# A change to a kernel

A Trainium2 kernel in raw Bass. Each change is traced through the code before it is run; then its result is given, and at the end why.

## The inputs

From the reference program:

~~~python
D_MODEL = 1024
BATCH = 1
SEQ = 256
DEPTH = 2
HEAD_DIM = 64
ATT_WIDTH = D_MODEL // 2
ATT_HEADS = ATT_WIDTH // HEAD_DIM
SG_WIDTH = D_MODEL // 4
SG_GROUPS = 4
SG_GROUP_DIM = SG_WIDTH // SG_GROUPS
CONV_WIDTH = D_MODEL // 4
MIX_WIDTH = ATT_WIDTH + SG_WIDTH + CONV_WIDTH
Q_OFF = 0
K_OFF = Q_OFF + ATT_WIDTH
V_OFF = K_OFF + ATT_WIDTH
SGU_OFF = V_OFF + ATT_WIDTH
SGV_OFF = SGU_OFF + SG_WIDTH
CA_OFF = SGV_OFF + SG_WIDTH
CG_OFF = CA_OFF + CONV_WIDTH
IN_COLS = CG_OFF + CONV_WIDTH
MOBA_BLOCK = 256
MOBA_TOPK = 3
Q_CHUNK = 128
SG_CHUNK = 128
CONV_TAPS = 31
ROPE_THETA = 10000.0
N_EXPERTS = 16
N_EXPERT_GROUPS = 4
EXPERTS_PER_GROUP = N_EXPERTS // N_EXPERT_GROUPS
TOP_K = 2
D_EXPERT = D_MODEL // 2
LN_EPS = 1e-5
NEG = -1e30
DEEPNORM_ALPHA = (2.0 * DEPTH) ** 0.25
DEEPNORM_BETA = (8.0 * DEPTH) ** -0.25
kernel_name = "hymba_moba_gmlp_conformer_grouped_moe"
_drawn_inputs = setup_inputs
def setup_inputs(seed: int = 0) -> dict:
    key = jax.random.key(seed)
    ks = jax.random.split(key, 24)
    f32 = jnp.float32
    nrm = lambda k, shape, sc: jax.random.normal(k, shape, f32) * sc
    gain = lambda k, shape: 1.0 + 0.02 * jax.random.normal(k, shape, f32)
    return {
        "x": jax.random.normal(ks[0], (BATCH, SEQ, D_MODEL), f32),
        "ln_in_g": gain(ks[1], (D_MODEL,)),
        "ln_in_b": nrm(ks[2], (D_MODEL,), 0.02),
        "w_in": nrm(ks[3], (DEPTH, D_MODEL, IN_COLS), D_MODEL ** -0.5),
        "w_out": nrm(ks[4], (DEPTH, MIX_WIDTH, D_MODEL), MIX_WIDTH ** -0.5 * DEEPNORM_BETA),
        "sg_ln_g": gain(ks[5], (DEPTH, SG_WIDTH)),
        "sg_ln_b": nrm(ks[6], (DEPTH, SG_WIDTH), 0.02),
        "sg_w": nrm(ks[7], (DEPTH, SG_GROUPS, SG_CHUNK, SG_CHUNK), SG_CHUNK ** -0.5),
        "sg_b": gain(ks[8], (DEPTH, SG_GROUPS, SG_CHUNK)),
        "conv_w": nrm(ks[9], (DEPTH, CONV_TAPS, CONV_WIDTH), CONV_TAPS ** -0.5),
        "conv_b": nrm(ks[10], (DEPTH, CONV_WIDTH), 0.02),
        "conv_ln_g": gain(ks[11], (DEPTH, CONV_WIDTH)),
        "conv_ln_b": nrm(ks[12], (DEPTH, CONV_WIDTH), 0.02),
        "ln_mix_g": gain(ks[13], (DEPTH, D_MODEL)),
        "ln_mix_b": nrm(ks[14], (DEPTH, D_MODEL), 0.02),
        "w_router": nrm(ks[15], (D_MODEL, N_EXPERTS), D_MODEL ** -0.5),
        "router_bias": nrm(ks[16], (N_EXPERTS,), 0.01),
        "w_gate": nrm(ks[17], (DEPTH, N_EXPERTS, D_MODEL, D_EXPERT), D_MODEL ** -0.5),
        "w_up": nrm(ks[18], (DEPTH, N_EXPERTS, D_MODEL, D_EXPERT), D_MODEL ** -0.5),
        "w_down": nrm(ks[19], (DEPTH, N_EXPERTS, D_EXPERT, D_MODEL), D_EXPERT ** -0.5 * DEEPNORM_BETA),
        "ln_ffn_g": gain(ks[20], (DEPTH, D_MODEL)),
        "ln_ffn_b": nrm(ks[21], (DEPTH, D_MODEL), 0.02),
    }
def setup_inputs(seed=0):
    import zlib
    import numpy as np
    out = dict(_drawn_inputs(seed))
    spreads = {}
    factors = {'sg_ln_g': 14.596,
     'sg_ln_b': 17.202,
     'sg_b': 4.627,
     'conv_b': 3.012,
     'conv_ln_g': 4.413,
     'conv_ln_b': 8.0}
    for name, (base, spread) in spreads.items():
        noise = np.random.default_rng([zlib.crc32(name.encode()), seed]).standard_normal(out[name].shape)
        drawn = base * np.exp(spread * noise) if base else spread * noise
        out[name] = __import__('jax').numpy.asarray(drawn.astype(out[name].dtype))
    for name, factor in factors.items():
        out[name] = (out[name] * factor).astype(out[name].dtype)
    return out
~~~

## The kernel

This version passes the check below. Parts that the changes do not touch are left out, as marked.

~~~python
import math
from contextlib import ExitStack
import numpy as np
import concourse.bass as bass
from concourse import mybir
ALU = mybir.AluOpType
ACT = mybir.ActivationFunctionType
AX_X = mybir.AxisListType.X
AX_XY = mybir.AxisListType.XY
F32 = mybir.dt.float32
BF16 = mybir.dt.bfloat16
I32 = mybir.dt.int32
F32R = mybir.dt.float32r
P = 128
SEQ = 256
TB = SEQ // P
D = 1024
KC = D // P
DEPTH = 2
HD = 64
HEADS = 8
ATT = HEADS * HD
SG = 256
GROUPS = 4
CV = 256
CB = CV // P
TAPS = 31
PAD = TAPS - 1
EXPERTS = 16
EGROUPS = 4
PER_GROUP = EXPERTS // EGROUPS
DE = 512
FC = DE // P
PAIRS = EXPERTS // 2
SLOTS = 64
ROUNDS = SEQ // SLOTS
EPS = 1e-5
NEG = -1e30
ALPHA = (2.0 * DEPTH) ** 0.25
SCALE = HD ** -0.5
BANK = 512
STRIP = 32
UNIT = 4096
RING = 8
SLABS = 5 + 2
PAIR_UNITS = 6
LAYER_UNITS = SLABS + PAIR_UNITS * PAIRS
WHOLE = (1, 2, 3, 4, 5, 6)
SLAB_COLS = [2048, 0, 512, 1536, 1024]
GROUP = 4
TURNS = GROUP * PAIR_UNITS // RING
ITERS = PAIRS // GROUP
assert GROUP * PAIR_UNITS % RING == 0
KEEP_START, KEEP_MIX, KEEP_ROUTER, KEEP_SLOTS = 18, 6, 18, 6
TR_ACT, TR_DVE = 2 * TB, 2 * TB
T_COS, T_SIN, T_IOTA, T_TIE, T_ID, T_FOLD, T_BEFORE, T_MASK = 0, 64, 128, 192, 208, 336, 352, 480
T_COLS = T_MASK + 256
# ... lines 58 to 64 stand in the diff
    t = np.zeros((P, T_COLS), np.float32)
    half = HD // 2
    inv = (10000.0 ** (-np.arange(half, dtype=np.float64) / half)).astype(np.float32)
    ang = np.arange(SEQ, dtype=np.float32)[:, None] * inv[None, :]
    for b in range(TB):
        t[:, T_COS + b * half:T_COS + (b + 1) * half] = np.cos(ang[b * P:(b + 1) * P].astype(np.float64))
        t[:, T_SIN + b * half:T_SIN + (b + 1) * half] = np.sin(ang[b * P:(b + 1) * P].astype(np.float64))
    t[:, T_IOTA:T_IOTA + SLOTS] = 1 + np.arange(SLOTS)
    t[:, T_TIE:T_TIE + 16] = (np.arange(4)[None, :] < np.arange(4)[:, None]).reshape(-1)
    r = np.arange(P)
    t[:, T_ID:T_ID + P] = r[:, None] == r[None, :]
    t[:, T_FOLD:T_FOLD + EXPERTS] = r[:, None] % STRIP == np.arange(EXPERTS)[None, :]
    t[:, T_BEFORE:T_BEFORE + P] = r[:, None] < r[None, :]
    t[:, T_MASK + P:T_MASK + 2 * P] = np.where(r[None, :] > r[:, None], np.float32(NEG), np.float32(0))
    return t
def trunk(nc, x, ln_in_g, ln_in_b, w_in, w_out, sg_ln_g, sg_ln_b, sg_w, sg_b, conv_w, conv_b,
          conv_ln_g, conv_ln_b, ln_mix_g, ln_mix_b, w_router, router_bias, w_gate, w_up, w_down,
          ln_ffn_g, ln_ffn_b, table, out):
    with ExitStack() as ctx:
        def sb(name, shape, dt=F32):
            return ctx.enter_context(nc.sbuf_tensor(name, [P] + shape, dt))
        def sem(name):
            return ctx.enter_context(nc.semaphore(name))
        bank = [ctx.enter_context(nc.psum_tensor(f"bank{i}", [P, BANK], F32)) for i in range(8)]
        ring = sb("ring", [RING, UNIT])
        ring_at = nc.sbuf_base - 4 * RING * UNIT
        h = sb("h", [TB, D])
        acc = h
        mix = sb("mix", [TB, D])
        mix_at = nc.sbuf_base - 4 * TB * D
        normal = mix
        xT_area = sb("xT_area", [KC * SEQ])
        xT = xT_area[:, :].rearrange("p (c t) -> p c t", c=KC)
        xT_at = nc.sbuf_base - 4 * KC * SEQ
        area_a = sb("area_a", [3072])
        area_a_at = nc.sbuf_base - 4 * 3072
        area_b = sb("area_b", [3072])
        area_b_at = nc.sbuf_base - 4 * 3072
        uv = sb("uv", [TB, 2 * SG])
        uv_at = nc.sbuf_base - 4 * TB * 2 * SG
        piece_area = sb("piece_area", [2 * TB * D - TB * 2 * SG])
        v_rows = mix[:, :, 0:ATT]
        glu = sb("glu", [CB, PAD + SEQ])
        conv = mix[:, 0, 0:CB * SEQ].rearrange("p (c t) -> p c t", c=CB)
        ln_par = sb("ln_par", [2, D])
# ... lines 110 to 123 left out
        mask_bf = sb("mask_bf", [2 * P], BF16)
        half_neg = sb("half_neg", [1])
        stats = sb("stats", [TB, 2, 6])
        mv = sb("mv", [TB, 2])
        n_ln = TB + DEPTH * LN_TILES
        var_eps = sb("var_eps", [n_ln])
        rstd = sb("rstd", [n_ln])
        row_max = sb("row_max", [TB, HEADS])
        neg_max = sb("neg_max", [TB, HEADS])
        row_sum = sb("row_sum", [TB, HEADS])
        row_inv = sb("row_inv", [TB, HEADS])
        gsum = sb("gsum", [3, TB * EGROUPS])
        mask_row = sb("mask_row", [TB, EXPERTS], BF16)
        wsum = sb("wsum", [2, TB])
        fullest = sb("fullest", [DEPTH], I32)
        slot = sb("slot", [TB, EXPERTS])
        gate = sb("gate", [TB, EXPERTS])
        slot_gate = sb("slot_gate", [2])
        qk_rows = area_a[:, 0:2048].rearrange("p (b n) -> p b n", b=TB)
        prob0 = area_a[:, 0:1024].rearrange("p (h k) -> p h k", h=HEADS)
        prob1 = area_a[:, 1024:3072].rearrange("p (h k) -> p h k", h=HEADS)
        part_logits = area_a[:, 2560:2816].rearrange("p (b t) -> p b t", b=TB)
        conv_sig = area_a[:, 2048:2560].rearrange("p (c t) -> p c t", c=CB)
        by_cos = [area_b[:, i * 1024:i * 1024 + 512] for i in range(2)]
        by_sin = [area_b[:, i * 1024 + 512:i * 1024 + 1024] for i in range(2)]
        qkT = area_b[:, 0:2048].rearrange("p (i c t) -> p i c t", i=2, c=HEADS // 2)
        probT = area_b[:, :].rearrange("p (g n) -> p g n", g=6)
        pick_w = area_b[:, 0:256].rearrange("p (b s) -> p b s", b=TB)
        silu = area_b[:, 512:1024]
        hid = area_b[:, 1024:1536]
        hidT = area_b[:, 1536:2048].rearrange("p (c s) -> p c s", c=FC)
        unread = area_b[:, 2464:2720]
        sgw_rows = area_a[:, 0:1024].rearrange("p (n s) -> p n s", n=DEPTH * GROUPS)
        taps_rows = area_a[0:DEPTH * TAPS + DEPTH, 1024:1280]
        sgb_rows = area_a[0:DEPTH * GROUPS, 1280:1408]
        orders = area_b[:, 0:3 * P]
        cmp = area_b[:, 2048:2048 + 2 * TB * EXPERTS * PER_GROUP].rearrange("p (i n) -> p i n", i=2)
        rt_e, score, biased, rank, sel = (
            area_b[:, 2304 + 32 * i:2336 + 32 * i].rearrange("p (b e) -> p b e", b=TB) for i in range(5))
        x_hi = nc.alloc_sbuf_tensor_at("x_hi", [P, KC, SEQ], F32R, offset=xT_at)
        x_lo = nc.alloc_sbuf_tensor_at("x_lo", [P, KC, SEQ], F32R, offset=area_b_at)
        w_split = [nc.alloc_sbuf_tensor_at(f"w_split{i}", [P, 2, BANK], F32R,
                                           offset=area_a_at + i * 4096 if i < 3 else area_b_at + 8192)
                   for i in range(SPLITS)]
        xi_hi = nc.alloc_sbuf_tensor_at("xi_hi", [P, KC, SEQ], F32R, offset=uv_at)
# ... lines 169 to 175 stand in the diff
        back = nc.alloc_sbuf_tensor_at("back", [P, TB, P], F32R, offset=area_b_at + 1024)
        n_hi = nc.alloc_sbuf_tensor_at("n_hi", [P, TB, D], F32R, offset=uv_at)
        n_lo = nc.alloc_sbuf_tensor_at("n_lo", [P, TB, D], F32R, offset=uv_at + 4 * TB * D)
        y_hi = nc.alloc_sbuf_tensor_at("y_hi", [P, D], F32R, offset=mix_at)
        y_lo = nc.alloc_sbuf_tensor_at("y_lo", [P, D], F32R, offset=mix_at + 4 * D)
        ident = tab[:, T_ID:T_ID + P]
        iota = tab[:, T_IOTA:T_IOTA + SLOTS]
        fold = tab[:, T_FOLD:T_FOLD + EXPERTS]
        tie = tab[:, T_TIE:T_TIE + 16].rearrange("p (i j) -> p i j", i=4)
        x_in = [sem(f"x_in{b}") for b in range(TB)]
        table_in = sem("table_in")
        setup_in = sem("setup_in")
        small_in = sem("small_in")
        par_in = sem("par_in")
        col_par_in = sem("col_par_in")
        out_done = sem("out_done")
        landed = [sem(f"landed{i}") for i in range(RING)]
        first_half_in = sem("first_half_in")
        used = sem("used")
        casts = sem("casts")
        pool_const = sem("pool_const")
        sgw_masked = sem("sgw_masked")
        setup_pe = sem("setup_pe")
        setup_copied = sem("setup_copied")
        norm_ready = sem("norm_ready")
        h_ready = sem("h_ready")
        result_ready = sem("result_ready")
        ln_var = sem("ln_var")
        ln_rstd = sem("ln_rstd")
        tr_pe = sem("tr_pe")
        tr_act = sem("tr_act")
        tr_dve = sem("tr_dve")
        sig_ready = sem("sig_ready")
        gain_step = sem("gain_step")
        gelu_ready = sem("gelu_ready")
        sgv_ready = sem("sgv_ready")
        conv_step = sem("conv_step")
        glu_ready = sem("glu_ready")
        convT_pe = sem("convT_pe")
        spatial_pe = sem("spatial_pe")
        conv_ln_done = sem("conv_ln_done")
        conv_out = sem("conv_out")
        sg_out = sem("sg_out")
        rot_products = sem("rot_products")
        rot_done = sem("rot_done")
        v0_pe = sem("v0_pe")
        v_ready = sem("v_ready")
# ... lines 223 to 257 left out
        class Pass:
            def __init__(self, name, used_sem, landed_sems, unit0, used0, pair0, rounds):
# ... lines 260 to 265 left out
                self.used = used_sem
# ... lines 267 to 273 left out
        for l in range(DEPTH):
            m = Pass("main", used, landed, l * LAYER_UNITS + SLABS, l * LAYER_UNITS + SLABS, l * PAIRS, 1)
            m.s = main_sems
            more_used = sem(f"more{l}_used")
            more_landed = [sem(f"more{l}_landed{i}") for i in range(RING)]
            o = Pass("more", more_used, more_landed, l * LAYER_UNITS + SLABS, RING, 0, ROUNDS - 1)
            o.s = moe_sems(f"more{l}")
            passes.append((m, o))
        def unit_at(n):
            return ring[:, n % RING, :]
        def wait_unit(pe, n):
            pe.wait_ge(landed[n % RING], 16 * (n // RING + 1))
# ... lines 286 to 289 left out
        def _(sp):
# ... lines 291 to 313 left out
            def load_slab(l, i, n):
                if n >= RING:
                    sp.wait_ge(used, n - RING + 1)
# ... lines 317 to 326 left out
                else:
                    sp.dma_start(dst, src).then_inc(landed[n % RING], 16)
            def load_pairs(l, ps, pairs, rnd, it):
                for j in range(pairs):
                    first = it * (2 * GROUP) + 2 * j
                    for u in range(PAIR_UNITS):
                        k = PAIR_UNITS * j + u
                        turn = rnd * (ITERS * GROUP * PAIR_UNITS) + it * (GROUP * PAIR_UNITS)
                        sp.wait_ge(ps.used, turn + (ps.used0 + k - RING + 1))
                        at = (ps.unit0 + k) % RING
# ... lines 337 to 352 left out
            for l in range(DEPTH):
                main, more = passes[l]
                for i in range(SLABS):
                    load_slab(l, i, l * LAYER_UNITS + i)
# ... lines 357 to 367 left out
                with sp.If(n > SLOTS):
                    sp.wait_ge(used, (l + 1) * LAYER_UNITS)
                    sp.sem_inc(more.used, RING)
# ... lines 371 to 373 left out
                    sp.wait_ge(more.used, RING + (ROUNDS - 1) * PAIRS * PAIR_UNITS)
# ... lines 375 to 379 left out
        def _(pe):
# ... lines 381 to 397 left out
            def turn(src, b):
                for half in range(2):
                    dst = bank[2 * b + half]
                    for c in range(4):
                        mm = pe.transpose(dst[:, c * P:(c + 1) * P], src[:, b, 4 * half + c::KC], ident)
                    mm.then_inc(tr_pe, 1)
            def shift_strips():
                for n in range(DEPTH):
                    for c in range(KC):
                        q = c % 4 * STRIP
                        mm = pe.matmul(bank[5][q:q + STRIP, n:n + 1], w_rt[:, c, :], col_par[:, 2 * n + 1, 1, c:c + 1],
                                       start=c < 4, stop=c >= 4)
                mm.then_inc(shift_pe, 1)
            def wait_xT(l, stage, b):
                pe.wait_ge(tr_act, TR_ACT * l + TB * (stage // 2) + b + 1)
                pe.wait_ge(tr_dve, TR_DVE * l + TB * (stage // 2) + b + 1)
            def block_slab(n, b, dst):
                wait_unit(pe, n)
                w = unit_at(n).rearrange("p (c n) -> p c n", c=KC)
                for c in range(KC):
                    mm = pe.matmul(dst[:, :], xT[:, c, b * P:(b + 1) * P], w[:, c, :],
                                   start=c == 0, stop=c == KC - 1)
                if b == TB - 1:
                    mm.then_inc(used, 1)
                return mm
            def product(l, i, b):
                n, k0 = i // KC, i % KC
                if k0 % 4 == 0:
                    pe.wait_ge(x_lo_ready, 2 * TB * l + TB * (k0 // 4) + b + 1)
                pe.wait_ge(w_lo_ready, 2 * KC * l + i + 1)
                w = w_split[i % SPLITS]
                for k, (x, part) in enumerate(((x_hi, 0), (x_hi, 1), (x_lo, 0))):
                    mm = pe.matmul(bank[4 + 2 * b + n][:, :], x[:, k0, b * P:(b + 1) * P], w[:, part, :],
                                   start=k0 == 0 and k == 0, stop=k0 == KC - 1 and k == 2)
                    if k0 == KC - 1 and b == 0 and k == 0:
                        mm.then_inc(used, 1)
                if b == TB - 1:
                    mm.then_inc(chunk_used, 1)
                return mm
            def in_product(l, i, b):
                n, c = i // KC, i % KC
                if i == 0:
                    pe.wait_ge(xi_hi_ready, TB * l + b + 1)
                    pe.wait_ge(xi_lo_ready, TB * l + b + 1)
                if b == 0:
# ... lines 443 to 457 stand in the diff
                groups_before = rnd * ITERS + it
                def nth(name, j, k=1, per=1):
                    pe.wait_ge(s[name], pairs_before * per + ((ps.pair0 + j) * per + k))
                def nth_group(name, g, k, per):
                    pe.wait_ge(s[name], groups_before * per + ((ps.pair0 // GROUP + g) * per + k))
                def landed_unit(k):
                    at = (ps.unit0 + k) % RING
                    turns = rnd * (ITERS * TURNS * 16) + it * (TURNS * 16)
                    pe.wait_ge(ps.landed[at], turns + 16 * ((ps.load0 + k) // RING + 1))
                    return ring[:, at, :]
                def gather(g, chunks):
                    for c in chunks:
                        if c >= 2:
                            nth_group("xe", g, c - 1, KC)
                        elif c == 0 and g:
                            nth("back", GROUP * g - 1)
                            nth("slot_gate", GROUP * g - 1)
                        for b in range(TB):
                            if c == 0:
                                nth_group("pick", g, b + 1, TB)
                            for part in (n_hi, n_lo):
                                mm = pe.matmul(bank[c % 2][:, :], part[:, b, c::KC], pick[:, b, :],
                                               start=b == 0 and part is n_hi, stop=b == TB - 1 and part is n_lo)
                        mm.then_inc(s["gathered"], 1)
                def turn_pick(j):
                    nth("pick_w", j)
                    for b in range(TB):
                        mm = pe.transpose(bank[j % 2][:, b * P:(b + 1) * P], pick_w[:, b, :], ident)
                    mm.then_inc(s["pick_t"], 1)
                def gate_up(j):
                    g, at = j // GROUP, (j % GROUP) * P
                    if ps.main and j in WHOLE:
                        for m in range(2):
                            w = [landed_unit(PAIR_UNITS * j + 2 * m + e) for e in range(2)]
                            for k in range(KC):
                                if j % GROUP == 0 and m == 0:
                                    if k == 4:
                                        gather(g, range(4, KC))
                                    nth_group("xe", g, k + 1, KC)
                                for e in range(2):
                                    mm = pe.matmul(bank[2 + m][e * SLOTS:(e + 1) * SLOTS, :],
                                                   xe[:, k, at + e * SLOTS:at + (e + 1) * SLOTS],
                                                   w[e][:, k * DE:(k + 1) * DE], start=k == 0, stop=k == KC - 1)
                                    if k == KC - 1:
                                        mm.then_inc(ps.used, 1)
                        return
                    for u in range(4):
# ... lines 505 to 515 left out
                        mm.then_inc(ps.used, 1)
# ... lines 517 to 521 left out
                def down(j):
                    nth("hidT", j)
                    if ps.main and j in WHOLE:
                        w = [landed_unit(PAIR_UNITS * j + 4 + e) for e in range(2)]
                        for n in range(2):
                            for k in range(FC):
                                for e in range(2):
# ... lines 529 to 532 left out
                                    if n and k == FC - 1:
                                        mm.then_inc(ps.used, 1)
# ... lines 535 to 537 left out
                    for u in range(2):
# ... lines 539 to 549 left out
                        mm.then_inc(ps.used, 1)
                def combine(j, parts):
                    for k in parts:
# ... lines 553 to 559 left out
                        elif j:
# ... lines 561 to 563 left out
                                           start=part is y_hi, stop=part is y_lo)
                        mm.then_inc(s["comb"], 1)
                fullest_here = None
                gather(0, range(0, 4))
                for j in range(pairs):
                    if ps.main and j == pairs - 1:
                        pe.wait_ge(routed, l + 1)
                        fullest_here = pe.value_load(fullest[0:1, l:l + 1], min_val=0, max_val=SEQ)
                    gate_up(j)
                    if j == 0:
                        turn_pick(0)
                        turn_hid(0)
                    else:
                        combine(j - 1, (0, 1))
                        turn_hid(j)
                        combine(j - 1, (2, 3))
                        turn_pick(j)
                    down(j)
                    if (j + 1) % GROUP == 0 and j + 1 < pairs:
                        gather((j + 1) // GROUP, range(0, 4))
                combine(pairs - 1, range(4))
                return fullest_here
            pe.wait_ge(pool_const, 4)
            keep_clock(5, KEEP_START)
            pe.wait_ge(table_in, 16)
            for l in range(DEPTH):
                u0 = l * LAYER_UNITS
                for b in range(TB):
                    pe.wait_ge(norm_ready, 2 * TB * l + b + 1)
                    turn(normal, b)
                wait_xT(l, 0, TB - 1)
                w = unit_at(u0).rearrange("p (c n) -> p c n", c=KC)
                for k in (2, 3, 0, 1):
                    if l == 0 and k == 2:
                        pe.wait_ge(first_half_in, 16)
                    elif k == (2, 0)[l == 0]:
                        wait_unit(pe, u0)
                    for c in range(KC):
                        mm = pe.matmul(bank[4 + k // 2][:, (k % 2) * SEQ:(k % 2 + 1) * SEQ],
                                       w[:, c, k * P:(k + 1) * P], xT[:, c, :], start=c == 0, stop=c == KC - 1)
                mm.then_inc(used, 1)
                if l == 0:
                    setup()
                for i in range(IN_CHUNKS):
                    if l == 0 and i == KC:
# ... lines 609 to 622 stand in the diff
                        for hp in range(HEADS // 2):
                            mm = pe.transpose(bank[2 * i + b][:, hp * P:(hp + 1) * P],
                                              qk_rows[:, b, i * ATT + hp * P:i * ATT + (hp + 1) * P], ident)
                        mm.then_inc(qkT_pe, 1)
                pe.wait_ge(gelu_ready, TB * (l + 1))
                pe.wait_ge(qkT_act, 4 * l + 2)
                for par in range(2):
                    pe.matmul(bank[6 + par][:, :], ident_bf[:, :],
                              mask_bf[:, P:2 * P].unsqueeze(1).to_broadcast([P, 4, P]), start=True, stop=False,
                              skip_group_check=True)
                for hp in range(HEADS // 2):
                    for par in range(2):
                        q = slice(par * HD, (par + 1) * HD)
                        mm = pe.matmul(bank[6 + par][:, hp * P:(hp + 1) * P], qkT[q, 0, hp, 0:P], qkT[q, 1, hp, 0:P],
                                       start=False, stop=True, skip_group_check=True)
                        if hp == HEADS // 2 - 1:
                            mm.then_inc(scores_pe, 1)
                pe.wait_ge(qkT_act, 4 * (l + 1))
                for i in range(4):
                    pe.matmul(bank[i][:, :], ident_bf[:, :],
                              mask_bf[:, :].unsqueeze(1).to_broadcast([P, 2, 2 * P]), start=True, stop=False,
                              skip_group_check=True)
                for hp in range(HEADS // 2):
                    for par in range(2):
                        q = slice(par * HD, (par + 1) * HD)
                        mm = pe.matmul(bank[2 * (hp // 2) + par][:, (hp % 2) * SEQ:(hp % 2 + 1) * SEQ],
                                       qkT[q, 0, hp, P:2 * P], qkT[q, 1, hp, :],
                                       start=False, stop=True, skip_group_check=True)
                        if hp % 2 == 1:
                            mm.then_inc(scores_pe, 1)
                pe.wait_ge(conv_ln_done, TB * (l + 1))
                pe.wait_ge(v_ready, TB * l + 1)
                pe.wait_ge(sgv_ready, TB * (l + 1))
                mixed = bank[4][:, :].rearrange("p (b n) -> p b n", b=TB)
                for g in range(GROUPS):
                    mm = pe.matmul(mixed[:, :, g * HD:(g + 1) * HD], sgwT[:, l, g, :],
                                   uv[:, :, SG + g * HD:SG + (g + 1) * HD], start=True, stop=True)
                mm.then_inc(spatial_pe, 1)
                block_slab(u0 + 4, 1, bank[5])
                for g in range(6):
                    pe.wait_ge(prob_ready, 3 * l + g // 2 + 1)
                    for i in range(4):
                        src = prob0[:, 4 * g + i, :] if g < 2 else prob1[:, 2 * g - 4 + i // 2, (i % 2) * P:(i % 2 + 1) * P]
                        mm = pe.transpose(bank[(g + 6) % 8][:, i * P:(i + 1) * P], src, ident)
                    mm.then_inc(probT_pe, 1)
# ... lines 668 to 740 left out
        def _(act):
# ... lines 742 to 760 left out
            def in_w_high(l, i):
                n = l * LAYER_UNITS + 1 + i // KC
                if i % KC == 0:
                    act.wait_ge(landed[n % RING], 16 * (n // RING + 1))
                if i >= IN_SPLITS:
                    act.wait_ge(in_chunk_used, IN_CHUNKS * l + i - IN_SPLITS + 1)
                act.activation(in_hi[i % IN_SPLITS][:, :], unit_at(n)[:, i % KC * BANK:(i % KC + 1) * BANK], ACT.Copy)\
                   .then_inc(in_hi_ready, 1)
            def w_high(l, i):
                n = l * LAYER_UNITS + 5 + i // KC
                if i % KC == 0:
                    act.wait_ge(landed[n % RING], 16 * (n // RING + 1))
# ... lines 773 to 795 left out
            def experts(l, ps, pairs, rnd, it):
# ... lines 797 to 805 left out
                        act.activation(xe[:, c, :], bank[c % 2][:, :], ACT.Identity,
                                       scale=col_par[:, 2 * l + 1, 0, c:c + 1], bias=col_par[:, 2 * l + 1, 1, c:c + 1])\
                           .then_inc(s["xe"], 1)
                for j in range(pairs):
                    if j % GROUP == 0:
                        tokens(j // GROUP)
                    act.wait_ge(ps.used, units_before + (ps.used0 + PAIR_UNITS * j + (2 if ps.main and j in WHOLE else 3)))
                    act.activation(silu, bank[2][:, :], ACT.Silu).then_inc(s["silu"], 1)
                    nth("pick_t", j)
                    act.activation(unread, bank[j % 2][:, 0:SEQ], ACT.Copy, accum_out=slot_gate[:, j % 2:j % 2 + 1])\
                       .then_inc(s["slot_gate"], 1)
                    nth("slot_gate", j)
                    if ps.main and j == 0:
                        act.wait_ge(h_ready, 2 * TB * (l + 1))
                    for n in range(2):
                        if n == 0:
                            nth("down_half", j)
                        else:
                            act.wait_ge(ps.used, units_before + (ps.used0 + PAIR_UNITS * (j + 1)))
                        act.activation(y_hi[:, n * BANK:(n + 1) * BANK], bank[5 + n][:, :], ACT.Copy,
                                       scale=slot_gate[:, j % 2:j % 2 + 1]).then_inc(s["y_hi"], 1)
            act.preload_act_table(ACT.Identity)
            act.wait_ge(col_par_in, 16 * 6)
            for l in range(DEPTH):
                scaled_columns(3 * l, 2 * l, [(0, 0), (1, 0)])
                in_x_high(l)
                for i in range(IN_SPLITS):
                    in_w_high(l, i)
                act.wait_ge(used, l * LAYER_UNITS + 1)
                act.activation(conv_sig, bank[5][:, :].rearrange("p (c t) -> p c t", c=CB), ACT.Sigmoid)\
                   .then_inc(sig_ready, 1)
                if l == 0:
                    act.wait_ge(setup_pe, DEPTH + 1)
                    nt = DEPTH * TAPS + DEPTH
                    act.activation(tapsT[:, :, :], bank[3][:, 0:CB * nt].rearrange("p (c k) -> p c k", c=CB), ACT.Copy)\
                       .then_inc(taps_copied, 1)
                    act.activation(sgbT[:, :], bank[3][:, 256:256 + DEPTH * GROUPS], ACT.Copy)
                    for n in range(DEPTH):
                        ins = act.activation(sgwT[:, n, :, :], bank[6 + n][:, :].rearrange("p (g t) -> p g t", g=GROUPS),
                                             ACT.Copy)
                    ins.then_inc(setup_copied, 1)
                for i in range(IN_SPLITS, IN_CHUNKS):
                    in_w_high(l, i)
                next_params(ln_mix_g[l], ln_mix_b[l], 2 * TB * l + TB)
                act.wait_ge(used, l * LAYER_UNITS + 4)
# ... lines 851 to 856 stand in the diff
                        act.wait_ge(qkT_pe, 4 * l + 2 * b + i + 1)
                        act.activation(qkT[:, i, :, b * P:(b + 1) * P],
                                       bank[2 * i + b][:, :].rearrange("p (c t) -> p c t", c=4), ACT.Copy)\
                           .then_inc(qkT_act, 1)
                act.wait_ge(conv_ln_done, TB * (l + 1))
                act.activation(mix[:, :, ATT + SG:D], mix[:, :, ATT + SG:D], ACT.Silu).then_inc(conv_out, 1)
                for qb in range(TB):
                    act.wait_ge(max_ready, TB * l + qb + 1)
                    for hd in range(HEADS):
                        if qb == 0:
                            src, dst = bank[6 + hd % 2][:, (hd // 2) * P:(hd // 2 + 1) * P], prob0[:, hd, :]
                        else:
                            src = bank[2 * (hd // 4) + hd % 2][:, (hd // 2 % 2) * SEQ:(hd // 2 % 2 + 1) * SEQ]
                            dst = prob1[:, hd, :]
                        act.activation(dst, src, ACT.Exp, bias=neg_max[:, qb, hd:hd + 1], scale=SCALE,
                                       accum_out=row_sum[:, qb, hd:hd + 1]).then_inc(exp_done, 1)
                act.wait_ge(used, l * LAYER_UNITS + 5)
                act.activation(v_rows[:, 1, :], bank[5][:, :], ACT.Copy).then_inc(v_ready, 1)
                for g in (1, 3, 5):
                    act.wait_ge(probT_pe, 6 * l + g + 1)
                    act.activation(probT[:, g, :], bank[(g + 6) % 8][:, :], ACT.Copy).then_inc(probT_act, 1)
                act.wait_ge(probT_pe, 6 * (l + 1))
                for i in range(SPLITS - 1):
                    w_high(l, i)
                x_high(l)
                act.wait_ge(tr_pe, 4 * (3 * l + 2))
                for i in range(SPLITS - 1, 2 * KC):
                    w_high(l, i)
                normal_high(l, 0)
                half_turned(l, 0)
                if l == 0:
                    act.wait_ge(shift_pe, 1)
                    act.activation(shift_logits[:, :], bank[5][:, 0:DEPTH], ACT.Copy).then_inc(shift_copied, 1)
                    act.wait_ge(shift_copied, 1)
                strips_out(l, 0)
                normal_high(l, 1)
                half_turned(l, 1)
                strips_out(l, 1)
                act.wait_ge(router_pe, l + 1)
                act.activation(rt_e[:, :, :], bank[5][:, 64:64 + TB * EXPERTS].rearrange("p (b e) -> p b e", b=TB),
                               ACT.Exp, scale=-1.0).then_inc(router_exp, 1)
                main, more = passes[l]
                experts(l, main, PAIRS, 0, 0)
                act.wait_ge(routed, l + 1)
                n = act.value_load(fullest[0:1, l:l + 1], min_val=0, max_val=SEQ)
# ... lines 902 to 968 left out
        def _(dve):
# ... lines 970 to 1022 left out
            def in_w_low(l, i):
                dve.wait_ge(in_hi_ready, IN_CHUNKS * l + i + 1)
                at, cols = (l * LAYER_UNITS + 1 + i // KC) % RING, slice(i % KC * BANK, (i % KC + 1) * BANK)
                dve.tensor_tensor(in_lo[at][:, cols], ring[:, at, cols], in_hi[i % IN_SPLITS][:, :].bitcast(F32),
                                  ALU.subtract).then_inc(in_lo_ready, 1)
            def w_low(l, i):
                dve.wait_ge(w_hi_ready, 2 * KC * l + i + 1)
                w, c = w_split[i % SPLITS], OUT_CHUNKS[i % KC]
                dve.tensor_tensor(w[:, 1, :], unit_at(l * LAYER_UNITS + 5 + i // KC)[:, c * BANK:(c + 1) * BANK],
# ... lines 1032 to 1112 left out
            def experts(l, ps, pairs, rnd, it):
# ... lines 1114 to 1151 left out
                for j in range(pairs):
                    nth("silu", j)
                    dve.wait_ge(ps.used, units_before + (ps.used0 + PAIR_UNITS * j + 4))
# ... lines 1155 to 1168 left out
                            picks((j + 1) // GROUP)
                        weighted_picks(j + 1)
                    for n in range(2):
                        nth("y_hi", j, n + 1, 2)
                        half = slice(n * BANK, (n + 1) * BANK)
                        dve.scalar_tensor_tensor(out=y_lo[:, half], in0=bank[5 + n][:, :],
                                                 scalar=slot_gate[:, j % 2:j % 2 + 1], in1=y_hi[:, half].bitcast(F32),
                                                 op0=ALU.mult, op1=ALU.subtract).then_inc(s["y_lo"], 1)
                for parts in ((0, 1), (2, 3)):
                    add_back(pairs - 1, parts)
                    sum_stats(pairs - 1, parts)
                dve.wait_ge(s["stats"], 4 * (rnd * ITERS + it + (l + 1 if ps.main else 1)))
                return fullest_here
            x_norm = []
            for b in range(TB):
                dve.wait_ge(x_in[b], 16)
                x_norm.append(norm_stats(h[:, b, :], b, D))
            for b in range(TB):
                norm_center(x_norm[b], h[:, b, :], b)
            dve.wait_ge(col_par_in, 16 * 6)
            for l in range(DEPTH):
                scaled_columns(3 * l, 2 * l)
                in_x_low(l)
                for i in range(IN_SPLITS):
                    in_w_low(l, i)
                if l == 0:
                    dve.wait_ge(pool_const, 4)
                dve.wait_ge(sig_ready, l + 1)
                dve.tensor_tensor(glu[:, :, PAD:PAD + SEQ], bank[4][:, :].rearrange("p (c t) -> p c t", c=CB),
                                  conv_sig, ALU.mult).then_inc(glu_ready, 1)
                dve.wait_ge(glu_ready, l + 1)
                dve.wait_ge(h_ready, 2 * TB * l + TB)
                if l == 0:
                    dve.wait_ge(taps_copied, 1)
                for k in range(TAPS):
                    for cb in range(CB):
                        n = CB * k + cb
                        tap = tapsT[:, cb, l * TAPS + k:l * TAPS + k + 1]
                        src = glu[:, cb, k:k + SEQ]
                        if k == 0:
                            ins = dve.tensor_scalar(conv[:, cb, :], src, tap,
                                                    tapsT[:, cb, DEPTH * TAPS + l:DEPTH * TAPS + l + 1], ALU.mult, ALU.add)
                        else:
                            dve.wait_ge(conv_step, CB * TAPS * l + n - 1)
# ... lines 1213 to 1227 stand in the diff
                layer_norms(lambda b: bank[4][:, b * CV:(b + 1) * CV], lambda b: mix[:, b, ATT + SG:D],
                            cv_ln[:, l, 0, :], cv_ln[:, l, 1, :], CV, conv_ln_done)
                dve.wait_ge(gelu_ready, TB * (l + 1))
                layer_norms(lambda b: uv[:, b, SG:2 * SG], lambda b: uv[:, b, SG:2 * SG],
                            sg_ln[:, l, 0, :], sg_ln[:, l, 1, :], SG, sgv_ready)
                for qb in range(TB):
                    for i in range((2, 4)[qb]):
                        dve.wait_ge(scores_pe, 6 * l + 2 * qb + i + 1)
                        if qb == 0:
                            src = bank[6 + i][:, :].rearrange("p (h k) -> p h k", h=4)
                            dst = row_max[:, 0, i::2]
                        else:
                            src = bank[i][:, :].rearrange("p (h k) -> p h k", h=2)
                            dst = row_max[:, 1, 4 * (i // 2) + i % 2:4 * (i // 2) + i % 2 + 3:2]
                        ins = dve.tensor_reduce(dst, src, AX_X, ALU.max)
                    step(ins)
                    dve.tensor_scalar(neg_max[:, qb, :], row_max[:, qb, :], -SCALE, None, ALU.mult).then_inc(max_ready, 1)
                over_sums(l, 0, 0, HEADS)
                dve.wait_ge(spatial_pe, l + 1)
                for b in range(TB):
                    for g in range(GROUPS):
                        ins = dve.scalar_tensor_tensor(
                            out=mix[:, b, ATT + g * HD:ATT + (g + 1) * HD],
                            in0=bank[4][:, b * SG + g * HD:b * SG + (g + 1) * HD],
                            scalar=sgbT[:, l * GROUPS + g:l * GROUPS + g + 1],
                            in1=uv[:, b, g * HD:(g + 1) * HD], op0=ALU.add, op1=ALU.mult)
                ins.then_inc(sg_out, 1)
                over_sums(l, 1, 0, HEADS // 2)
                over_sums(l, 1, HEADS // 2, HEADS)
                for g in (0, 2, 4):
                    dve.wait_ge(probT_pe, 6 * l + g + 1)
                    dve.tensor_copy(probT[:, g, :], bank[(g + 6) % 8][:, :]).then_inc(probT_dve, 1)
                for i in range(SPLITS - 1):
                    w_low(l, i)
                x_low(l)
                for i in range(SPLITS - 1, 2 * KC):
                    w_low(l, i)
                    if i in (KC + 2, KC + 4):
                        dve.wait_ge(chunk_used, 2 * KC * l + KC)
                        residual(l, (i - KC - 2) // 2, 0)
                for b in range(TB):
                    if b == 0:
                        dve.wait_ge(proj_pe, l + 1)
                    else:
# ... lines 1272 to 1316 left out
~~~

## The check

Each version is built for the chip and then run in the instruction-level simulator with its race detector on. The run must end, and the outputs must be finite and agree with the reference within bounds. A version can fail by a data race, a semaphore race, a deadlock, NaN or inf, wrong values, a read of memory that it has not written, or a refusal by the build. The simulator fills memory that was never written with NaN and refuses most reads of bytes that still belong to an earlier tile.

## Change 1, to the kernel above

~~~diff
--- before.py
+++ after.py
@@ -58,7 +58,9 @@
 OUT_CHUNKS = [4, 5, 6, 7, 0, 1, 2, 3]
 SPLITS = 4
 IN_SPLITS = 7
-IN_CHUNKS = 2 * KC
+IN_SLABS = 3
+IN_CHUNKS = IN_SLABS * KC
+IN_BANKS = ((0, 1), (2, 3), (6, 7))
 LN_TILES = 4 * TB
 COL_NORMS = 2 * DEPTH
 def constants():
@@ -169,7 +171,7 @@
         xi_lo = nc.alloc_sbuf_tensor_at("xi_lo", [P, KC, SEQ], F32R, offset=area_b_at + 4096)
         in_hi_at = [uv_at + 8192 + 2048 * i for i in range(4)] + [area_b_at + 2048, area_a_at + 6144, area_a_at + 10240]
         in_hi = [nc.alloc_sbuf_tensor_at(f"in_hi{i}", [P, BANK], F32R, offset=at) for i, at in enumerate(in_hi_at)]
-        in_slots = sorted({(l * LAYER_UNITS + 1 + n) % RING for l in range(DEPTH) for n in range(2)})
+        in_slots = sorted({(l * LAYER_UNITS + 1 + n) % RING for l in range(DEPTH) for n in range(IN_SLABS)})
         in_lo = {at: nc.alloc_sbuf_tensor_at(f"in_lo{at}", [P, UNIT], F32R, offset=ring_at + 4 * UNIT * at) for at in in_slots}
         xe = nc.alloc_sbuf_tensor_at("xe", [P, KC, GROUP * P], F32, offset=xT_at)
         pick = nc.alloc_sbuf_tensor_at("pick", [P, TB, GROUP * P], F32R, offset=area_a_at + 8192)
@@ -443,15 +445,12 @@
                     pe.wait_ge(in_lo_ready, IN_CHUNKS * l + i + 1)
                 w_hi, w_lo = in_hi[i % IN_SPLITS][:, :], in_lo[(l * LAYER_UNITS + 1 + n) % RING][:, c * BANK:(c + 1) * BANK]
                 for k, (x, w) in enumerate(((xi_hi, w_hi), (xi_lo, w_hi), (xi_hi, w_lo))):
-                    mm = pe.matmul(bank[2 * n + b][:, :], x[:, c, b * P:(b + 1) * P], w,
+                    mm = pe.matmul(bank[IN_BANKS[n][b]][:, :], x[:, c, b * P:(b + 1) * P], w,
                                    start=c == 0 and k == 0, stop=c == KC - 1 and k == 2)
                     if b == TB - 1 and k == 1:
                         mm.then_inc(in_chunk_used, 1)
                 if b == TB - 1 and c == KC - 1:
                     mm.then_inc(used, 1)
-            def rows_slab(n, banks):
-                for b in range(TB):
-                    block_slab(n, b, bank[banks[b]])
             def experts(l, ps, pairs, rnd, it):
                 s = ps.s
                 pairs_before = rnd * PAIRS + it * GROUP
@@ -609,14 +608,13 @@
                         pe.wait_ge(setup_copied, 1)
                     for b in range(TB):
                         in_product(l, i, b)
-                rows_slab(u0 + 3, (6, 7))
+                block_slab(u0 + 4, 0, bank[5]).then_inc(v0_pe, 1)
                 pe.wait_ge(conv_step, CB * TAPS * (l + 1))
                 for b in range(TB):
                     for cb in range(CB):
                         mm = pe.transpose(bank[4][:, b * CV + cb * P:b * CV + (cb + 1) * P],
                                           conv[:, cb, b * P:(b + 1) * P], ident)
                 mm.then_inc(convT_pe, 1)
-                block_slab(u0 + 4, 0, bank[5]).then_inc(v0_pe, 1)
                 pe.wait_ge(rot_done, 2 * TB * (l + 1))
                 for b in range(TB):
                     for i in range(2):
@@ -851,6 +849,7 @@
                 for b in range(TB):
                     act.activation(uv[:, b, :], bank[6 + b][:, :], ACT.Gelu_apprx_tanh).then_inc(gelu_ready, 1)
                 act.wait_ge(v0_pe, l + 1)
+                act.wait_ge(convT_pe, l + 1)
                 act.activation(v_rows[:, 0, :], bank[5][:, :], ACT.Copy).then_inc(v_ready, 1)
                 for b in range(TB):
                     for i in range(2):
@@ -1213,15 +1212,18 @@
                             ins = dve.scalar_tensor_tensor(out=conv[:, cb, :], in0=src, scalar=tap,
                                                            in1=conv[:, cb, :], op0=ALU.mult, op1=ALU.add)
                         ins.then_inc(conv_step, 1)
-                    if k % 2 == 1 and IN_SPLITS + k // 2 < IN_CHUNKS:
-                        in_w_low(l, IN_SPLITS + k // 2)
+                    if k < 2 * (2 * KC - IN_SPLITS):
+                        if k % 2 == 1:
+                            in_w_low(l, IN_SPLITS + k // 2)
+                    elif k + IN_SPLITS - 2 * KC + IN_SPLITS < IN_CHUNKS:
+                        in_w_low(l, k + IN_SPLITS - 2 * KC + IN_SPLITS)
                 if l == 0:
                     dve.wait_ge(small_in, 16 * 7)
                     dve.tensor_copy(before_bf[:, :], orders[:, 0:P]).then_inc(casts, 1)
                     dve.tensor_copy(ident_bf[:, :], ident).then_inc(casts, 1)
                     dve.tensor_copy(mask_bf[:, :], orders[:, P:3 * P]).then_inc(casts, 1)
                     dve.wait_ge(casts, 3)
-                dve.wait_ge(used, l * LAYER_UNITS + 3)
+                dve.wait_ge(used, l * LAYER_UNITS + 1 + IN_SLABS)
                 rotary_products(l, 0)
                 rotary_products(l, 1)
                 dve.wait_ge(convT_pe, l + 1)
~~~

### Trace

1. Diff, in order.
 - Constants: `IN_CHUNKS` 16 → 24; `IN_BANKS` names banks (0,1), (2,3), (6,7).
 - `in_slots` and `in_lo` cover three slabs.
 - `in_product` writes `bank[IN_BANKS[n][b]]`; `rows_slab` is deleted.
 - PE order: the `rows_slab(u0 + 3, (6, 7))` call goes, and the slab 4 block 0 product into bank 5 moves ahead of the `conv_step` wait.
 - ACT: new `convT_pe` wait before `v_rows[:, 0, :]` is written.
 - DVE: a new schedule of `in_w_low` inside the tap loop; the rotary wait goes from `+ 3` to `+ 1 + IN_SLABS` = +4.

2. Slots. LAYER_UNITS = 7 + 48 = 55. Layer 0 uses units 1, 2, 3, in slots 1, 2, 3. Layer 1 uses 56, 57, 58, in slots 0, 1, 2. `in_slots` is {0,1,2,3}, so every key exists. `in_lo` aliases ring slots at fixed offsets and takes no new space; each view is 16384 bytes, exactly one unit.

3. DVE schedule. Do all of chunks 7..23 get a low part, once each and in order? The threshold is 2*(16−7) = 18. For k < 18 and odd: k=1 → 7, k=3 → 8, k=17 → 15. From k=18 the index is k − 2: k=18 → 16, k=25 → 23, and k=26 → 24 fails `< IN_CHUNKS`. With the first seven from `range(IN_SPLITS)` the total is 24 per layer, matching `IN_CHUNKS * l + i + 1`.

4. ACT counts. `for i in range(IN_SPLITS, IN_CHUNKS)` runs to 23, so `in_hi_ready` gains 24 per layer. The wait for i ≥ 7 is `in_chunk_used >= 24*l + i − 6`. PE increments once per chunk at b=1, k=1, also 24 per layer. Chunk 23 needs 17 increments, meaning chunk 16 is done with its high weights; 23 % 7 = 2 = 16 % 7, the right buffer. The DVE read of that same buffer was finished too, because PE waited on `in_lo_ready` for chunk 16 before multiplying.

5. Does slab 3's data have a landing wait now that PE's `wait_unit(pe, u0+3)` is gone? `if i % KC == 0: act.wait_ge(landed[n % RING], ...)` fires at i = 16 with n = 3 or 58. DVE reads the slot after `in_hi_ready`, and PE reads `in_lo` after `in_lo_ready`. The chain is complete. PE no longer reads the raw slab 3 unit, so the in-place subtraction destroys nothing needed. Every DVE read of a chunk is in the same elementwise instruction that overwrites it, as in slabs 1 and 2.

6. Weight layout and bank shape. `block_slab` views a unit as "p (c n)" with n = 512, and `in_product` slices `c * BANK:(c + 1) * BANK`: identical. The loader's middle lines are left out, but slabs 0 and 4 are read in that layout as well. The output is [128, 512] fp32, one 2 KiB bank. Start is at c=0,k=0 and stop at c=7,k=2, and bank 6 and bank 7 alternate as separate groups, so neither start clears the other's bits.

7. The `used` order. Slab 0 gives +1, slabs 1, 2, 3 give +2, +3, +4, and slab 4 gives +5 at its block 1. ACT's `used >= l*LAYER_UNITS + 4` for gelu therefore still means banks 6 and 7 are final. The increment sits on the last b=1 matmul, and the Trainium skill's "TensorE: Matmul & The Clock Gate" states that MATMULs start and complete in program order, so bank 6 is final too. Each increment follows the last read of its slot, so SP's reload is ordered.

8. Banks 6 and 7 before chunk 16. In layer 0 `setup` fills them for `sgwT`; ACT copies them before `setup_copied`, which PE awaits at i == KC = 8. Banks 2 and 3 are covered by that same wait. In layer 1 the new use comes after the same `norm_ready` and transposition waits as the former one, plus all of slabs 1 and 2. On the other side, PE waits `gelu_ready` before the masks go into `bank[6 + par]`.

9. Bank 5, moved product. Previously the `conv_step` wait stood between the sigmoid's read of bank 5 and the v product. What replaces it? PE has waited for `in_lo_ready` up to 24(l+1). DVE issued `in_w_low(7)` after `dve.wait_ge(sig_ready, l + 1)`. So the sigmoid is complete before the v product begins. No other printed reader of bank 5 is alive there: in layer 0 ACT reads bank 5 for `shift_logits` only much later, against `shift_pe`. The next write of bank 5, `block_slab(u0 + 4, 1, bank[5])`, stands behind `v_ready`.

10. Bank 4. The transposes of `conv` follow the `conv_step` wait, and DVE read bank 4 for `glu` before the first tap. Moving v0 changes nothing for this bank.

11. The v rows. `conv` is `mix[:, 0, 0:512]` and `v_rows[:, 0, :]` is the same 2048 bytes. `v0_pe` now fires before the transposes read `conv`, so alone it would let ACT overwrite them. The added `act.wait_ge(convT_pe, l + 1)` meets this: `convT_pe` rises once per layer, on the last transpose, and that also implies the DVE taps are complete.

12. Longer lifetimes: `xi_hi`, `xi_lo` and `in_hi` stay alive through chunk 23. `uv` (first 4096 bytes of `xi_hi`) is written after used +4. `by_cos`/`by_sin` at area_b 0..8192 overlap `in_hi[4]` (2048..4096) and `xi_lo` (from 4096); `rotary_products` starts after used +4. `qk_rows` (area_a 0..8192) overlaps `in_hi[5]` at 6144..8192, and the rotated rows come after those products. `orders` ends at byte 1536 of area_b, below 2048. `conv_sig` is area_a 8192..10240, below `in_hi[6]` at 10240. Pool's lines are left out; any rotation work there needs the products first.

13. Deadlock. For chunk i, ACT needs PE at i − 7, PE needs DVE at that chunk, DVE needs ACT's high part of it: strictly descending. ACT's `convT_pe` wait needs `conv_step` 62(l+1), whose DVE taps need only `in_hi_ready` up to 24, issued earlier on ACT. PE needs `rot_done`, which follows DVE's rotary products; these need used +4, already issued ahead of the `conv_step` wait. `v_ready` is asked for only after the transposes. `next_params` has hidden lines, but DVE itself passes the same-valued `h_ready` wait before the taps. No cycle appears.

14. Numerics. Slab 3 now uses three split products in float32r, the method already used for slabs 1 and 2 with the same moving and stationary shapes. It should match the full product closely. The tap recurrence keeps its `n - 1` waits; the extra subtractions touch only ring and `in_hi` bytes.

15. Weighing. No step ends in a fault. The riskiest access is ACT's write of `v_rows[:, 0, :]` over `conv`, closed by `act.wait_ge(convT_pe, l + 1)`; next is the early bank 5 product, closed by `sig_ready` through `in_lo_ready`. What remains open is a hidden reader tied to the former counts. The forecast is that the version passes.

Verdict before the run: it passes the check (chance of passing: 88 in 100).

### Result

The version passed the check. It also gave the right result on a Trainium2 chip.

## Why change 1 passed

A near version failed with a data race:

~~~text
RaceCondition: Single-core race (core 0)
WRITE(mix) without proper synchronization with prior op READ(mix) which is PE instruction #230, but this WRITE is only synchronized with PE instructions through #229.
Prior Instruction I-952 :  PE Matmult wait:S[conv_step]>=62 out=[dt.float32@bank4_set:[[512, 128], [1, 128]]] in=[dt.float32@tab_set+208:[[352, 128], [1, 128]], dt.float32@mix_set:[[2048, 128], [1, 128]]] start_tensor_calc=True stop_tensor_calc=True is_transpose=True tile_size=(128, 128) tile_position=(0, 0) 
[cut]
~~~

From that version to this one:

~~~diff
--- before.py
+++ after.py
@@ -850,4 +850,5 @@
                     act.activation(uv[:, b, :], bank[6 + b][:, :], ACT.Gelu_apprx_tanh).then_inc(gelu_ready, 1)
                 act.wait_ge(v0_pe, l + 1)
+                act.wait_ge(convT_pe, l + 1)
                 act.activation(v_rows[:, 0, :], bank[5][:, :], ACT.Copy).then_inc(v_ready, 1)
                 for b in range(TB):
~~~

The easiest place to break was the shared bytes of `mix`. `conv` is `mix[:, 0, 0:CB * SEQ]` and `v_rows[:, 0, :]` covers the same 512 columns. PE formerly transposed `conv` before it issued `block_slab(u0 + 4, 0, bank[5]).then_inc(v0_pe, 1)`. The Trainium skill's "TensorE: Matmul & The Clock Gate" says MATMULs complete in program order, so ACT's `act.wait_ge(v0_pe, l + 1)` also covered those reads. The change issues the product before `pe.wait_ge(conv_step, CB * TAPS * (l + 1))`, so `v0_pe` says nothing about the transposes. The added `act.wait_ge(convT_pe, l + 1)` restores the order, because `convT_pe` rises on the last transpose.

The near version lacks only that line. Its message names the reader: PE instruction #230, a transpose of `mix` into bank 4 that waits for `conv_step` >= 62, that is 2 * 31 in layer 0. The write is synchronized only through #229, likely the `v0_pe` product. The writer is not named; it is likely the `v_rows[:, 0, :]` copy.

The early write into bank 5 is closed separately. DVE passes `sig_ready` before it issues `in_w_low` for chunk 7, and PE must see that chunk's `in_lo_ready` before it reaches the product.

The trace in hindsight. The forecast was right. Step 11 decided it: it named the shared 2048 bytes, saw that `v0_pe` now comes before the transposes, and closed this with `convT_pe`. Step 13 contains a false "only": "whose DVE taps need only `in_hi_ready` up to 24". Before the taps DVE also waits for `sig_ready`, `glu_ready` and `h_ready`, and in layer 0 for `taps_copied`; the layer 1 count is 48. Its conclusion of no cycle stands. The recounts hold: 7 + 9 + 8 = 24 low parts, and 17 increments for chunk 23. Steps 6, 12 and 13 touched left-out lines (the loader, Pool, `next_params`). The pass settles those doubts for this run, as well as the numerical closeness assumed in step 14.

To carry over. When a product that signals a semaphore is moved ahead of other reads on the same engine, check which later writers relied on that semaphore to cover those reads through the old order, and whether each now waits for the reads themselves.
